# A change to a kernel

A Trainium2 kernel in raw Bass. Each change is traced through the code before it is run; then its result is given, and at the end why.

## The inputs

From the reference program:

~~~python
D_MODEL = 1024
BATCH = 1
SEQ = 128
DEPTH = 1
DEC_BATCH = 1
DEC_SEQ = 2048
PAST_LEN = 128
GRID_W = 64
D_HYENA = 512
D_RET = 512
N_RET_HEADS = 4
RET_HEAD_DIM = D_RET // N_RET_HEADS
RET_CHUNK = 128
SHORT_CONV = 3
FILTER_EMB = 33
FILTER_HIDDEN = 64
N_EXPERTS = 16
EC_CAPACITY_FACTOR = 2
D_EXPERT = 1024
ROPE_BASE = 10000.0
EPS = 1e-6
IN_COLS = 3 * D_HYENA + 4 * D_RET + 2 * D_MODEL
kernel_name = "hybrid_hyena_retention_ec_dit_step"
F32 = jnp.float32
~~~

The reference program's inputs, by name, type and shape:

~~~text
x_prompt: float32 [1, 128, 1024]
x_sample: float32 [1, 2048, 1024]
state_ret_fwd: float32 [1, 1, 4, 128, 128]
state_ret_bwd: float32 [1, 1, 4, 128, 128]
c: float32 [1, 1024]
c_ctx: float32 [1024]
w_mod: float32 [1, 1024, 6144]
b_mod: float32 [1, 6144]
norm1_g: float32 [1, 1024]
w_in: float32 [1, 1024, 5632]
hy_conv_w: float32 [1, 3, 1536]
hy_conv_b: float32 [1, 1536]
hy_f_w1: float32 [1, 33, 64]
hy_f_b1: float32 [1, 64]
hy_f_freq: float32 [1, 64]
hy_f_w2: float32 [1, 64, 64]
hy_f_b2: float32 [1, 64]
hy_f_w3: float32 [1, 64, 1024]
hy_decay: float32 [1, 1024]
hy_bias: float32 [1, 512]
ret_decay_fwd: float32 [1, 4]
ret_decay_bwd: float32 [1, 4]
ret_gn_g: float32 [1, 512]
w_hy_o: float32 [1, 512, 1024]
w_ret_o: float32 [1, 512, 1024]
w_out: float32 [1, 1024, 1024]
norm2_g: float32 [1, 1024]
w_router: float32 [1, 1024, 16]
w_e_gate: float32 [1, 16, 1024, 1024]
w_e_up: float32 [1, 16, 1024, 1024]
w_e_down: float32 [1, 16, 1024, 1024]
norm_f_g: float32 [1024]
~~~

## The kernel

This version passes the check below. Parts that the changes do not touch are left out, as marked.

~~~python
import numpy as np
import concourse.bass as bass
from concourse import mybir
from contextlib import ExitStack
F32 = mybir.dt.float32
I32 = mybir.dt.int32
BF16 = mybir.dt.bfloat16
F32R = mybir.dt.float32r
ALU = mybir.AluOpType
ACT = mybir.ActivationFunctionType
AX = mybir.AxisListType
P = 128
DM = 1024
KT = DM // P
LAT, CTX = 2048, 128
NLAT = LAT // P
NT = NLAT + 1
# ... lines 18 to 20 left out
HEADS, HD = 4, 128
NE, CAP, CCAP = 16, 2 * LAT // 16, 2 * CTX // 16
# ... lines 23 to 29 left out
        self.sem = sem
        self.steps, self.k, self.next = list(steps), len(steps), 0
        assert len(set(self.steps)) == self.k
    def give(self, eng):
        eng.sem_inc(self.sem, 2 * self.k)
    def at(self, rnd, step):
        return (rnd + 2) * self.k + self.steps.index(step) + 1
    def inc(self, step):
        assert self.steps[self.next % self.k] == step, (self.steps[self.next % self.k], step)
        self.next += 1
        return self.sem, 1
# ... lines 41 to 55 left out
    sb = lambda n, sh, dt=F32: ctx.enter_context(nc.sbuf_tensor(f"{phase}_{n}", sh, dt))
    pb = lambda n, sh: ctx.enter_context(nc.psum_tensor(f"{phase}_{n}", sh, F32))
# ... lines 58 to 61 left out
HAD = 16
def had(sp, *sems):
    for each in sems:
        for sem in each if isinstance(each, list) else [each]:
            sp.sem_inc(sem, HAD)
def retire(sp, s):
    for sem in s["last"]:
        sp.sem_clear(sem)
def take(v, k):
    return bass.ds(v, k)
# ... lines 72 to 149 left out
def phase_filters(nc, d, s):
# ... lines 151 to 156 left out
    with ExitStack() as ctx:
        sb, pb, sem, counted = makers(nc, ctx, s, "filters")
# ... lines 159 to 185 left out
        bank = pb("bank1", [P, 8, 512])
# ... lines 187 to 193 left out
        AL = counted("act_layer", ["a0", "a1", "a2", "a3", "a4", "s0", "a5", "s1", "a6", "s2", "a7", "s3", "a8", "s4",
# ... lines 195 to 197 left out
        PR, AR, GR = counted("pe_mod_row", ["row"]), counted("act_mod_row", ["row"]), counted("pool_mod_row", ["row"])
# ... lines 199 to 242 left out
                sp.wait_ge(GR.sem, GR.at(CH - 1, "row"))
# ... lines 244 to 270 left out
                    pe.wait_ge(AR.sem, AR.at(t - 1, "row"))
# ... lines 272 to 322 left out
                        pe.wait_ge(GR.sem, GR.at(3, "row"))
                        pe.wait_ge(AR.sem, AR.at(4, "row"))
# ... lines 325 to 368 left out
                    act.wait_ge(PR.sem, PR.at(t - 2, "row"))
                    act.activation(parts[:, t % 2, :], pm, ACT.Copy).then_inc(*AM.inc("parts"))
                def mod_row(t):
                    act.wait_ge(PR.sem, PR.at(t, "row"))
# ... lines 373 to 474 left out
                    g.wait_ge(AR.sem, AR.at(t, "row"))
                    g.tensor_tensor(mrow[:, cut], mrow[:, cut], bmod[:, cut], ALU.add).then_inc(*GR.inc("row"))
def layout(x):
# ... lines 478 to 505 left out
    gate, up = (x[n][0].reshape(NE, KT, P, KT, P).transpose(0, 3, 2, 1, 4).reshape(NE, KT, P, DM)
# ... lines 507 to 511 left out
    sb = lambda n, sh, dt=F32: ctx.enter_context(nc.sbuf_tensor(n, sh, dt))
    return {
        "own": [], "last": [], "stack": ExitStack(), "last_stack": ExitStack(),
        "ident": sb("ident", [P, P]),
# ... lines 516 to 541 left out
    act.activation(y, a, ACT.Exp, scale=-1.0).then_inc(done_a, 1)
    act.wait_ge(done_v, 2)
    act.activation(r, w, ACT.Ln).then_inc(done_a, 1)
def phase_tokens(nc, d, s):
    with ExitStack() as ctx:
        sb, pb, sem, counted = makers(nc, ctx, s, "tokens")
# ... lines 548 to 550 left out
        ssq = sb("ssq", [P, 2])
        rstd = sb("rstd", [P, 2])
        eps = sb("eps", [P, 1])
        xn = sb("xn", [P, DM])
        hT = sb("hT", [P, KT, P])
# ... lines 556 to 575 left out
        tp = pb("tp", [P, KT * P])
# ... lines 577 to 597 left out
        VB = counted("dve_back", ["qc", "qs1", "qs2", "q", "kc", "ks1", "ks2", "k",
                                         "s0", "s1", "s2", "s3"])
        GB = counted("pool_back", ["vzf", "vzb", "gs"])
        LOOP = NLAT - 2
        with nc.Block() as block:
# ... lines 603 to 668 left out
            def _(pe):
                PF.give(pe)
                PB.give(pe)
                def front(t, h):
                    pe.wait_ge(AF.sem, AF.at(t, "xn"))
                    pe.wait_ge(AF.sem, AF.at(t - 1, "h3"))
                    pe.wait_ge(VF.sem, VF.at(t - 1, "h7"))
                    for k in range(KT):
                        mm = pe.transpose(tp[:, P * k:P * k + P], xn[:, P * k:P * k + P], s["ident"][:])
                    mm.then_inc(*PF.inc("xT"))
# ... lines 679 to 721 left out
            def _(act):
# ... lines 723 to 731 left out
                def front(t, h, cond, k):
# ... lines 733 to 739 left out
                    act.wait_ge(VF.sem, VF.at(t, "rstd"))
# ... lines 741 to 744 left out
                    for m in range(KT // 2):
                        act.activation(hT[:, m, :], tp[:, P * m:P * m + P], ACT.Identity,
                                       bias=s["shift1"][:, m, cond:cond + 1], scale=s["scale1"][:, m, cond:cond + 1])\
# ... lines 748 to 782 left out
            def _(v):
# ... lines 784 to 789 left out
                def front(t, h, cond, k):
                    v.wait_ge(PF.sem, PF.at(t, "xT"))
                    v.wait_ge(hst, 16 * t + HAD)
                    v.wait_ge(AF.sem, AF.at(t - 1, "high"))
                    for m in range(KT // 2, KT):
                        v.tensor_scalar(hT[:, m, :], tp[:, P * m:P * m + P], s["scale1"][:, m, cond:cond + 1],
                                        s["shift1"][:, m, cond:cond + 1], ALU.mult, ALU.add).then_inc(*VF.inc(f"h{m}"))
                    v.wait_ge(AF.sem, AF.at(t, "high"))
                    v.wait_ge(VF.sem, VF.at(t, "h7"))
                    v.wait_ge(PB.sem, PB.at(t - 2, "g"))
                    v.tensor_tensor(hl[:, h].rearrange("p a b -> p (a b)"), hT[:].rearrange("p a b -> p (a b)"),
                                    hh[:, h].rearrange("p a b -> p (a b)").bitcast(F32), ALU.subtract)\
                     .then_inc(*VF.inc("low"))
                def norm(t, h):
                    v.wait_ge(AF.sem, AF.at(t, "sqrt"))
                    v.reciprocal(rstd[:, h:h + 1], rstd[:, h:h + 1]).then_inc(*VF.inc("rstd"))
                def turn(t, h, k, n, name):
                    v.wait_ge(PB.sem, PB.at(t, name))
                    if n == 0:
                        v.wait_ge(rld[h], 16 * (k + 1))
                    v.wait_ge(PB.sem, PB.at(t - 1, "kvb" if n else "qkT"))
                    v.wait_ge(VB.sem, VB.at(t, "q") if n else VB.at(t - 1, "k"))
                    heads = lambda a: a.rearrange("p (e c) -> p e c", e=HEADS)
                    v.tensor_tensor(heads(cosm[:]), heads(pq[n][:]),
                                    rope[:, h, 2 * n, :].unsqueeze(1).broadcast_to([P, HEADS, P]), ALU.mult)\
                     .then_inc(*VB.inc(name + "c"))
                    part = lambda a: a.rearrange("p (e g u c) -> p e g u c", e=HEADS, g=2, u=2)
                    sin = rope[:, h, 2 * n + 1, :].rearrange("p (g u c) -> p g u c", g=2, u=2)
                    for u in range(2):
                        v.tensor_tensor(part(sinm[:])[:, :, :, u, :], part(pq[n][:])[:, :, :, 1 - u, :],
                                        sin[:, :, u, :].unsqueeze(1).broadcast_to([P, HEADS, 2, 32]), ALU.mult)\
                         .then_inc(*VB.inc(f"{name}s{u + 1}"))
                    v.wait_ge(VB.sem, VB.at(t, name + "s2"))
                    v.tensor_tensor(qk[:, n, :], cosm[:], sinm[:], ALU.add).then_inc(*VB.inc(name))
# ... lines 824 to 859 left out
            def _(g):
# ... lines 861 to 863 left out
                def back(t, h, k):
                    g.wait_ge(AB.sem, AB.at(t, "v"))
                    g.wait_ge(PB.sem, PB.at(t - 1, "kvb"))
                    for n, name in enumerate(("vzf", "vzb")):
                        g.tensor_tensor(vz[:, n, :].rearrange("p (e c) -> p e c", e=HEADS),
                                        vs[:, h, :].rearrange("p (e c) -> p e c", e=HEADS),
                                        zeta[:, 4 * n:4 * n + 4].unsqueeze(2).broadcast_to([P, HEADS, P]), ALU.mult)\
                         .then_inc(*GB.inc(name))
                    g.wait_ge(AB.sem, AB.at(t, "silu"))
                    g.tensor_tensor(gs[:, h, :], gs[:, h, :], gn[:], ALU.mult).then_inc(*GB.inc("gs"))
# ... lines 874 to 882 left out
def phase_hyena_in(nc, d, s):
    GR = N2 // 4
    NB = len(COLUMNS)
    with ExitStack() as ctx:
        sb, pb, sem, counted = makers(nc, ctx, s, "hyin")
# ... lines 888 to 924 left out
        AZ = counted("act_z", sum([zs[m] + [f"c{m}"] for m in range(3)], []))
# ... lines 926 to 934 left out
        with nc.Block() as block:
# ... lines 936 to 975 left out
            def _(pe):
# ... lines 977 to 979 left out
                def turn(i, g):
                    if g < 2:
                        pe.wait_ge(VT.sem, VT.at(i - 1, f"T{GR - 1}" if g else "TC"))
                    else:
                        pe.wait_ge(VT.sem, VT.at(i, f"T{g - 2}"))
                    if g == 0:
                        pe.wait_ge(VC.sem, VC.at(i, "u"))
                    if g == GR:
                        pe.transpose(pt[:, 0, 0:P], u[:, LAT:TOK], s["ident"][:]).then_inc(*PT.inc("TC"))
                        return
                    for q in range(2):
                        at = K1 * (4 * g + 2 * q)
                        mm = pe.transpose(pt[:, g % 2, P * q:P * q + P], u[:, at:at + P], s["ident"][:])
                    mm.then_inc(*PT.inc(f"T{g}"))
# ... lines 994 to 1004 left out
                for i in range(CB):
                    for m in range(3):
                        slot = (3 * i + m) % 2
# ... lines 1008 to 1027 left out
            def _(act):
# ... lines 1029 to 1031 left out
                def split(i, m):
                    slot = (3 * i + m) % 2
# ... lines 1034 to 1058 left out
                for i in range(CB):
                    for m in range(3):
# ... lines 1061 to 1077 left out
                        act.activation(c[:, m % 2, 1:ZW - 1], z[:, 1:ZW - 1], ACT.Identity,
                                       bias=conv[:, i:i + 1, m, 3], scale=conv[:, i:i + 1, m, 1]).then_inc(*AZ.inc(f"c{m}"))
# ... lines 1080 to 1083 left out
            def _(v):
# ... lines 1085 to 1087 left out
                def split(i, m):
                    slot = (3 * i + m) % 2
# ... lines 1090 to 1093 left out
                def turned(i, g):
                    if g == GR:
                        v.wait_ge(PT.sem, PT.at(i, "TC"))
                        v.wait_ge(cst, 16 * i + HAD)
                        v.tensor_copy(uc[:], pt[:, 0, 0:P]).then_inc(*VT.inc("TC"))
                        return
                    v.wait_ge(PT.sem, PT.at(i, f"T{g}"))
                    v.wait_ge(PS.sem, PS.at(i, f"S{g - 2}") if g >= 2 else PS.at(i - 1, f"S{g + GR - 2}"))
                    v.tensor_copy(ut[:, g % 2, :], pt[:, g % 2, 0:256]).then_inc(*VT.inc(f"T{g}"))
# ... lines 1103 to 1144 left out
def phase_middle(nc, d, s):
# ... lines 1146 to 1151 left out
    with ExitStack() as ctx:
        sb, pb, sem, counted = makers(nc, ctx, s, "middle")
# ... lines 1154 to 1169 left out
        pr = sb("pr", [P, 4, 512])
# ... lines 1171 to 1187 left out
        rstd = sb("rstd5", [P, 2, HEADS])
# ... lines 1189 to 1192 left out
        bank = pb("bank4", [P, 8, 512])
        pk, pu, pq = bank[:, 0:2, :], bank[:, 2:4, :], bank[:, 4, :]
        pS, pO, pY = bank[:, 5, :], bank[:, 6, :], bank[:, 7, :]
        py, pcr, pcy = bank[:, 0:4, :], bank[:, 0:2, :], bank[:, 4, :]
# ... lines 1197 to 1215 left out
        VB = counted("dve_norm", [f"st{e}" for e in range(HEADS)] + ["spare"] + [f"mv{e}" for e in range(HEADS)] +
                   ["rstd"] + [f"n{e}" for e in range(HEADS)] + ["y"])
# ... lines 1218 to 1223 left out
        with nc.Block() as block:
# ... lines 1225 to 1302 left out
            def _(pe):
                for steps in (PS, PB, PF, PO, PY, PH):
                    steps.give(pe)
                def front(t):
                    m = t % SL
                    pe.wait_ge(ldp[m], 48 * (t // SL + 1))
                    for b in range(2):
                        rows = slice(64 * b, 64 * b + 64)
                        pe.wait_ge(AS.sem, AS.at(t - 1, f"k{b}"))
                        mm = pe.matmul(pk[:, b, :], tg[rows, m, P:2 * P], ks[rows, m, :], start=True, stop=True)
                    mm.then_inc(*PS.inc("k"))
                    for b in range(2):
                        rows = slice(64 * b, 64 * b + 64)
                        pe.wait_ge(VS.sem, VS.at(t - 1, f"a{b}"))
                        mm = pe.matmul(pu[:, b, :], tg[rows, m, 0:P], us[rows, m, :], start=True, stop=True)
                    mm.then_inc(*PS.inc("u"))
                def back(t):
                    m = t % SL
                    pe.wait_ge(VS.sem, VS.at(t, "a1"))
                    pe.wait_ge(AB.sem, AB.at(t - 1, "q"))
                    for b in range(2):
                        rows = slice(64 * b, 64 * b + 64)
                        mm = pe.matmul(pq[rows, :], tg[:, m, 256 + 64 * b:320 + 64 * b], a[:, t % 2, b, :],
                                       start=True, stop=True)
                    mm.then_inc(*PB.inc("q"))
# ... lines 1328 to 1354 left out
                def turn(r):
                    pe.wait_ge(VB.sem, VB.at(r, "y"))
                    pe.wait_ge(AY.sem, AY.at(r - 1, "yT"))
                    for e in range(HEADS):
                        cut = slice(P * e, P * e + P)
                        mm = pe.transpose(pY[:, cut], y[:, r % 2, cut], s["ident"][:])
                    mm.then_inc(*PY.inc("yT"))
# ... lines 1362 to 1407 left out
            def _(act):
                for steps in (AS, AB, AD, AY):
                    steps.give(act)
                def front(t):
                    act.wait_ge(PS.sem, PS.at(t, "k"))
                    for b in range(2):
                        act.wait_ge(VS.sem, VS.at(t - 2, f"a{b}"))
                        act.activation(kk[:, t % 2, b, :], pk[:, b, :], ACT.Copy).then_inc(*AS.inc(f"k{b}"))
                def back(t):
                    act.wait_ge(stp[t % 2], 16 * (t // 2) + HAD)
                    act.wait_ge(PB.sem, PB.at(t, "q"))
                    act.activation(q[:, t % 2, :], pq[:], ACT.Copy).then_inc(*AB.inc("q"))
# ... lines 1420 to 1423 left out
                def std(r):
                    act.wait_ge(VB.sem, VB.at(r, "mv3"))
                    act.activation(rstd[:, r % 2, :], mv[:, r % 2, :, 1], ACT.Sqrt, bias=eps[:]).then_inc(*AD.inc("std"))
                def copy(r):
                    h = r % 2
                    act.wait_ge(PY.sem, PY.at(r, "yT"))
                    act.wait_ge(st[h], 16 * (r // 2) + HAD)
                    act.activation(yT[:, h].rearrange("p a b -> p (a b)"), pY[:], ACT.Copy).then_inc(*AY.inc("yT"))
                    act.wait_ge(AY.sem, AY.at(r, "yT"))
                    act.dma_start(d["yret"][:, :, take(chunk(r) * P, P)], yT[:, h]).then_inc(st[h], 16)
                front(0)
                act.wait_ge(ldc, 32)
                act.activation(dec[:], lg[:], ACT.Exp, scale=float(P)).then_inc(cs, 1)
                for n in range(2):
                    for e in range(HEADS):
                        act.activation(xi[:, n, e, :], dist[:, 2 + n, :], ACT.Exp,
                                       scale=lg[:, 4 * n + e:4 * n + e + 1]).then_inc(cs, 1)
                act.wait_ge(cv, 8)
                act.activation(mask[:], mask[:], ACT.Exp).then_inc(ca, 1)
# ... lines 1443 to 1456 left out
            def _(v):
# ... lines 1458 to 1480 left out
                def norm(r):
                    m, h = r % SL, r % 2
                    v.wait_ge(AD.sem, AD.at(r, "std"))
                    v.reciprocal(rstd[:, h, :], rstd[:, h, :]).then_inc(*VB.inc("rstd"))
                    v.wait_ge(VB.sem, VB.at(r, "rstd"))
                    v.wait_ge(PY.sem, PY.at(r - 2, "yT"))
                    for e in range(HEADS):
                        cut = slice(P * e, P * e + P)
                        v.tensor_scalar(on[:, h, cut], pO[:, cut], mv[:, h, e, 0:1], rstd[:, h, e:e + 1],
                                        ALU.subtract, ALU.mult).then_inc(*VB.inc(f"n{e}"))
                    v.wait_ge(VB.sem, VB.at(r, "n3"))
                    v.tensor_tensor(y[:, h, :], on[:, h, :], gs[:, m, :], ALU.mult).then_inc(*VB.inc("y"))
                def hyena(i, groups):
# ... lines 1494 to 1496 left out
                    v.wait_ge(sty[h], 16 * (i // 2) + HAD)
# ... lines 1498 to 1507 left out
                for e in range(HEADS):
                    v.scalar_tensor_tensor(mask[:, e, :], dist[:, 1, :], lg[:, 4 + e:5 + e], mask[:, e, :],
                                           ALU.mult, ALU.add).then_inc(cv, 1)
                v.wait_ge(ca, 1)
                v.tensor_tensor(mask[:], mask[:], s["ident"][:].unsqueeze(1).broadcast_to([P, HEADS, P]), ALU.add)\
# ... lines 1513 to 1516 left out
                for r in range(ROUNDS):
# ... lines 1518 to 1526 left out
                    if r == DONE + 1:
                        v.wait_ge(cpe, 1)
                        for n, (x, k) in enumerate(((0, 0), (1, 1), (0, 1), (1, 0))):
                            v.tensor_tensor(pr[:, n, :], pcr[:, x, :], kc[:, k, :], ALU.mult).then_inc(cdv, 1)
                        v.wait_ge(cdv, 4)
                        v.tensor_tensor(pr[:, 0, :], pr[:, 0, :], pr[:, 1, :], ALU.subtract).then_inc(cdv, 1)
                        v.wait_ge(cdv, 5)
                        v.tensor_tensor(pr[:, 1, :], pr[:, 2, :], pr[:, 3, :], ALU.add).then_inc(cdv, 1)
# ... lines 1535 to 1548 left out
            def _(g):
# ... lines 1550 to 1553 left out
                def front(r):
                    m, h = r % SL, r % 2
                    g.wait_ge(ld[m], 80 * (r // SL) + (48 if r == NLAT else 80))
                    g.wait_ge(PO.sem, PO.at(r - 2, "o"))
                    for n, name in enumerate(("qf", "qb")):
                        g.tensor_tensor(qx[:, h, n, :], qkT[:, m, 0, :], xi[:, n].rearrange("p e c -> p (e c)"),
                                        ALU.mult).then_inc(*GF.inc(name))
# ... lines 1561 to 1575 left out
def phase_merge(nc, d, s):
    HC = KT // 2
    NB, BW = len(BLOCKS), BLOCKS[0][1]
    ROUNDS = 2 * NB
    with ExitStack() as ctx:
        sb, pb, sem, counted = makers(nc, ctx, s, "merge")
# ... lines 1582 to 1587 left out
        hT = sb("hT6", [P, 4, 2, BW])
# ... lines 1589 to 1593 left out
        gate = sb("gate", [P, 2, 2, BW])
# ... lines 1595 to 1597 left out
        py = pb("py6", [P, 2, 2, 512])
# ... lines 1599 to 1611 left out
        def last(steps, r, name, c):
            return steps.at(r, f"{name}{c - 2}") if c >= 2 else steps.at(r - 1, f"{name}{c + HC - 2}")
        with nc.Block() as block:
            @block.sync
            def _(sp):
                had(sp, st)
                def load_h(r, k):
# ... lines 1619 to 1621 left out
                    sp.dma_start(hT[:, k, :, 0:n], d["hT"][:, 2 * k:2 * k + 2, at:at + n]).then_inc(hld[k], 16)
# ... lines 1623 to 1678 left out
                for h in range(2):
                    sp.wait_ge(st[h], 16 * ROUNDS * HC // 2 + HAD)
                retire(sp, s)
            @block.tensor
            def _(pe):
                PS.give(pe)
                def body(r, half, n):
                    for c in range(HC):
                        p = c % 2
                        for j in range(2):
                            name = names[j]
                            pe.wait_ge(g_dve, 2 * (HC * half + c) + j + 1)
                            pe.wait_ge(AS.sem, last(AS, r, name, c))
# ... lines 1692 to 1698 left out
                        for j in range(2):
                            pe.wait_ge(VS.sem, last(VS, r, "ab"[j], c))
# ... lines 1701 to 1711 left out
            def _(act):
                for steps in (AS, AH, AY):
                    steps.give(act)
                def split_h(r, k):
# ... lines 1716 to 1718 left out
                    act.activation(hh[:, 2 * k:2 * k + 2, 0:n], hT[:, k, :, 0:n], ACT.Copy).then_inc(*AH.inc(f"h{k}"))
# ... lines 1720 to 1748 left out
                for r in range(ROUNDS):
# ... lines 1750 to 1753 left out
                    for c in range(HC):
                        for j in range(2):
                            act.wait_ge(VS.sem, last(VS, r, "ab"[j], c))
                            act.wait_ge(PS.sem, PS.at(r, f"{names[j]}{c}"))
                            act.activation(gate[:, c % 2, j, 0:n], pg[:, c % 2, j, 0:n], ACT.Sigmoid)\
# ... lines 1759 to 1775 left out
            def _(v):
                for steps in (VS, VH, VY):
                    steps.give(v)
                def split_h(r, k):
                    n = BLOCKS[r % NB][1]
                    v.wait_ge(AH.sem, AH.at(r, f"h{k}"))
                    v.tensor_tensor(hl[:, 2 * k:2 * k + 2, 0:n], hT[:, k, :, 0:n], hh[:, 2 * k:2 * k + 2, 0:n].bitcast(F32),
# ... lines 1783 to 1814 left out
                for r in range(ROUNDS):
# ... lines 1816 to 1819 left out
                    for c in range(HC):
# ... lines 1821 to 1834 left out
                        v.wait_ge(st[p], r * 32 + (16 * (c // 2) + HAD))
                        v.tensor_tensor(m[:, p, 0:n], py[:, p, 0, 0:n], gate[:, p, 0, 0:n], ALU.mult)\
# ... lines 1837 to 1839 left out
                        v.tensor_tensor(part[:, p, 0:n], py[:, p, 1, 0:n], gate[:, p, 1, 0:n], ALU.mult)\
                         .then_inc(*VS.inc(f"b{c}"))
                        v.wait_ge(VS.sem, VS.at(r, f"b{c}"))
                        v.tensor_tensor(m[:, p, 0:n], m[:, p, 0:n], part[:, p, 0:n], ALU.add)\
# ... lines 1844 to 1847 left out
ROW = DM + NE
def phase_out(nc, d, s):
    LOOP = NLAT - 2
    with ExitStack() as ctx:
        sb, pb, sem, counted = makers(nc, ctx, s, "out")
# ... lines 1853 to 1855 left out
        wr = sb("w_router", [P, KT, NE])
        gate = sb("gate1", [P, 2, DM])
        scale = sb("scale2", [P, 2, DM])
        shift = sb("shift2", [P, 2, DM])
        gn = sb("gn2", [P, DM])
        mh = sb("mT_high", [P, 2, KT, P], F32R)
        ml = sb("mT_low", [P, 2, KT, P], F32R)
        mT = sb("mT", [P, 2, KT, P])
# ... lines 1864 to 1870 stand in the diff
        mx = sb("mx", [P, 2])
        ex = sb("ex", [P, 2, NE])
# ... lines 1873 to 1879 stand in the diff
        w_act, w_dve = sem("w_high_ready"), sem("w_split")
        mld = [sem(f"ld_m{h}") for h in range(2)]
        ld = [sem(f"ld_t{h}") for h in range(2)]
        xst = [sem(f"st_x{h}") for h in range(2)]
        rst = [sem(f"st_row{h}") for h in range(2)]
        cv = sem("consts6")
        PF = counted("pe_proj", ["o"])
# ... lines 1887 to 1894 stand in the diff
                had(sp, xst, rst)
                def load(t, h, at):
                    sp.wait_ge(VF.sem, VF.at(t - 2, "low"))
                    sp.dma_start(mT[:, h], d["merged"][:, :, take(at, P)]).then_inc(mld[h], 16)
                def load_x(t, h, k):
                    sp.wait_ge(VB.sem, VB.at(t - 2, "h2a"))
                    sp.wait_ge(xst[h], 16 * k + HAD)
                    sp.dma_start(x[:, h, :], d["xs"][take(t, 1)]).then_inc(ld[h], 16)
                def stores(t, h, k, more):
# ... lines 1904 to 1917 stand in the diff
                load(1, 1, P)
                sp.dma_start(wr[:], d["w_router"]).then_inc(ldw, 16)
                sp.dma_start(gn[:], d["norm2_g"].partition_broadcast(P)).then_inc(ldw, 16)
                for n in range(2):
                    for dst, col in ((gate, 2), (shift, 3), (scale, 4)):
                        sp.dma_start(dst[:, n, :], d["mod"][n:n + 1, DM * col:DM * col + DM].partition_broadcast(P))\
# ... lines 1924 to 1927 left out
                with sp.Fori(0, LOOP // 2, 1) as i:
# ... lines 1929 to 1931 left out
                for t in range(LOOP + 1, NT + 1):
                    if t < NT:
                        stores(t, t % 2, t // 2, t + 2 < NT)
                    store_row(t - 1, (t - 1) % 2)
                for h in range(2):
                    sp.wait_ge(xst[h], 16 * ((NT + 1 - h) // 2) + HAD)
                    sp.wait_ge(rst[h], 16 * ((NT + 1 - h) // 2) + HAD)
                retire(sp, s)
            @block.tensor
            def _(pe):
                PF.give(pe)
                PB.give(pe)
                PR.give(pe)
# ... lines 1945 to 1951 stand in the diff
                            if q % 2 == 0:
                                pe.wait_ge(w_dve, 4 * j + q // 2 + 1)
                            mm = product(pe, po[:, h, cols], (mh[:, h, q, :], ml[:, h, q, :]), (wh[:, q, cols], wl[:, q, cols]),
                                         q == 0, q == KT - 1)
                    mm.then_inc(*PF.inc("o"))
                def turn(t, h):
                    pe.wait_ge(VB.sem, VB.at(t, "h2"))
# ... lines 1959 to 1972 stand in the diff
                front(1, 1, 0)
                turn(0, 0)
                with pe.Fori(0, LOOP // 2, 1) as i:
                    for h in range(2):
# ... lines 1977 to 1988 stand in the diff
                AF.give(act)
                AR.give(act)
                act.wait_ge(cv, 1)
                def front(t, h, k):
                    act.wait_ge(mld[h], 16 * (k + 1))
# ... lines 1994 to 2031 stand in the diff
                    v.wait_ge(AF.sem, AF.at(t, "high"))
                    v.tensor_tensor(ml[:, h].rearrange("p a b -> p (a b)"), mT[:, h].rearrange("p a b -> p (a b)"), mh[:, h].rearrange("p a b -> p (a b)").bitcast(F32),
                                    ALU.subtract).then_inc(*VF.inc("low"))
                VF.give(v)
                VR.give(v)
                front(0, 0)
                for j, (c, k) in enumerate(PIECES):
                    v.wait_ge(w_act, j + 1)
                    v.tensor_tensor(wl[:, k:k + 2, c:c + 512], w[:, k:k + 2, c:c + 512],
                                    wh[:, k:k + 2, c:c + 512].bitcast(F32), ALU.subtract).then_inc(w_dve, 1)
                front(1, 1)
                v.wait_ge(ldw, 16 * 8)
# ... lines 2044 to 2088 stand in the diff
NS = len(STREAM)
LEAD = 2
RINGS = {"gu": 4, "d": 4}
STAGES = {"gu": 4, "d": KT}
CUT = DM // 4
def place(name):
# ... lines 2095 to 2098 left out
def phase_experts(nc, d, s):
    DIGITS = 15
    with ExitStack() as ctx:
        sb, pb, sem, counted = makers(nc, ctx, s, "experts")
# ... lines 2103 to 2107 left out
        pos, slot = lay[:, 0:3, :], lay[:, 3:5, :].rearrange("p a b -> p (a b)")
# ... lines 2109 to 2119 left out
        below = sb("below", [P, NLAT, CAP], BF16)
# ... lines 2121 to 2125 left out
        xs = sb("xg", [P, 3, ROW])
# ... lines 2127 to 2138 left out
        rms = sb("final_rms", [P, NT + 3])
# ... lines 2140 to 2148 left out
        bank = pb("bank9", [P, 8, 512])
        pg, pu, pd, pcx, px = bank[:, 0, :], bank[:, 1, :], bank[:, 2:6, :], bank[:, 6, :], bank[:, 7, :]
        pr, pi = bank[:, 2:4, :], bank[:, 7, SLOTS:SLOTS + 8]
# ... lines 2152 to 2159 left out
        RB = counted("dve_bits", ["cand", "bit", "count", "ml", "mc", "step", "thr"])
# ... lines 2161 to 2170 left out
        AX, VX = (counted(f"{n}_xT", [f"x{k}" for k in range(KT)]) for n in ("act", "dve"))
# ... lines 2172 to 2174 left out
        VM = counted("dve_below", [f"m{n}" for n in range(NLAT)] + ["mc"])
# ... lines 2176 to 2178 left out
        LOOP = NE - 2
        LAST = NE - 1
        BATCHES = [(0, 5), (5, 9), (9, 14), (14, NT)]
# ... lines 2182 to 2187 left out
        AF = counted("act_final", [n for b, (t0, t1) in enumerate(BATCHES) for n in [f"sq{t}" for t in range(t0, t1)] + [f"std{b}"]] +
                     ["r0", "r1", "r2", "rstd"])
        VF = counted("dve_final", ["one", "eps", "cid"] + [n for b, (t0, t1) in enumerate(BATCHES)
                                                          for n in [f"inv{b}"] + [f"y{t}" for t in range(t0, t1)]] +
# ... lines 2192 to 2196 left out
        SQUARES = {2: (0, 2), 3: (2, 5), 4: (5, 8), 5: (8, 11), 6: (11, 14), 7: (14, NT)}
        SCALED = {3: 0, 5: 1, 6: 2, 7: 3}
        def final(e):
            return isinstance(e, int) and e == LAST
        def tile_out(t):
            return d["y_sample"][t * P:t * P + P, :] if t < NLAT else d["y_prompt"]
        def experts(eng, body):
            with eng.Fori(0, LOOP // 2, 1) as i:
                for h in range(2):
                    body(i * 2 + h, h, i, True, True)
            for e in range(LOOP, NE):
                body(e, e % 2, e // 2, e + 1 < NE, e + 2 < NE)
        def ahead(e, at):
            return (e, at) if at < NS else (e + 1, at - NS)
        def back(e, kind, n):
            return (e, named(kind, n)) if n >= 0 else (e - 1, named(kind, n + COUNT[kind]))
        with nc.Block() as block:
            @block.sync
            def _(sp):
                sp.dma_start(band[:], d["band"]).then_inc(ldb, 16)
                for dst, src in ((seg, d["seg"]), (caps[:], d["caps"]), (slot[:], d["slot"])):
# ... lines 2218 to 2221 left out
                def loads(e):
                    for at, name in enumerate(STREAM):
                        kind, n = place(name)
                        j = n % STAGES[kind]
                        r, freed = back(e, kind, n - STAGES[kind])
# ... lines 2227 to 2229 left out
                        sp.dma_start(raw[kind][:, j:j + 1, :], d["w_stream"][take(e * NS + at, 1)].rearrange("e p c -> p e c"))\
                          .then_inc(rld[kind][j], 16)
                with sp.Fori(0, NE, 1) as e:
                    loads(e)
                sp.wait_ge(PW.sem, PW.at(NE - 1, "context"))
                retire(sp, s)
            @block.tensor
            def _(pe):
# ... lines 2238 to 2244 left out
                pe.transpose(pr[:, 0, 3 * P:4 * P], spread, s["ident"][:]).then_inc(*Q1.inc("prob"))
# ... lines 2246 to 2266 left out
                def turn(q, to):
                    for n, (at, m) in enumerate(GROUPS):
                        mm = pe.transpose(to[:, at:at + m], xs[0:m, n, P * q:P * q + P], s["ident"][0:m, 0:m])
                    mm.then_inc(*PX.inc(f"x{q}"))
# ... lines 2271 to 2284 left out
                def down(e, f):
                    w, j = f % RINGS["d"], f % 2
                    high, low = wh["d"], wl["d"]
                    first, last = f == 0, f == KT - 1
# ... lines 2289 to 2336 left out
            def _(act):
# ... lines 2338 to 2341 left out
                def split(e, at):
# ... lines 2343 to 2346 left out
                    act.wait_ge(PW.sem, PW.at(*back(e, kind, n - RINGS[kind])))
# ... lines 2348 to 2353 left out
                def turned(e, h, q, src):
                    act.wait_ge(PX.sem, PX.at(e, f"x{q}"))
                    act.activation(xh[:, h, q, :], src[:, 0:SLOTS], ACT.Copy).then_inc(*AX.inc(f"x{q}"))
# ... lines 2357 to 2366 left out
                def roots(b):
                    t0, t1 = BATCHES[b]
                    act.wait_ge(AF.sem, AF.at(0, f"sq{t1 - 1}"))
                    act.wait_ge(VF.sem, VF.at(0, "eps"))
                    act.activation(rms[:, t0:t1], rms[:, t0:t1], ACT.Sqrt, bias=eps[:]).then_inc(*AF.inc(f"std{b}"))
# ... lines 2372 to 2375 left out
                def body(e, h, k, one, two):
# ... lines 2377 to 2405 left out
                    if final(e):
                        for n, (at, m) in enumerate(GROUPS):
                            act.wait_ge(VF.sem, VF.at(0, f"s{n}"))
                            act.wait_ge(AF.sem, AF.at(0, f"r{n - 1}" if n else "std3"))
                            act.activation(junk[0:m, :], ye[0:m, n, :], ACT.Square, scale=DM ** -0.5,
                                           accum_out=rms[0:m, NT + n:NT + n + 1]).then_inc(*AF.inc(f"r{n}"))
                        act.wait_ge(AF.sem, AF.at(0, "r2"))
                        act.activation(rms[:, NT:NT + 3], rms[:, NT:NT + 3], ACT.Sqrt, bias=eps[:]).then_inc(*AF.inc("rstd"))
                experts(act, body)
            @block.vector
            def _(v):
# ... lines 2417 to 2427 left out
                v.tensor_copy(arr[:, 2, 0:P:8], s["aff"][:, NLAT, :]).then_inc(*R0.inc("ac"))
                v.wait_ge(ldb, 16)
                v.tensor_tensor(spread.rearrange("p (e g) -> p e g", g=8), s["aff"][:, NLAT, :].unsqueeze(2).broadcast_to([P, NE, 8]),
                                band[:].unsqueeze(1).broadcast_to([P, NE, 8]), ALU.mult).then_inc(*R0.inc("as"))
                v.wait_ge(Q1.sem, Q1.at(0, "prob"))
                v.tensor_copy(prob[:].rearrange("p a b -> p (a b)"), pr[:, 0, 0:3 * P]).then_inc(*R0.inc("prob"))
# ... lines 2434 to 2443 left out
                for i in range(DIGITS):
# ... lines 2445 to 2449 left out
                    for n, src in enumerate((flat_l, few[:])):
                        for j in range(3):
                            mm = v.tensor_scalar(passing[n][j], src, cand[:, n, j:j + 1].bitcast(F32), 0.0, ALU.is_ge, ALU.add,
                                                 accum_out=cnt[:, 3 * n + j:3 * n + j + 1])
                    mm.then_inc(*RB.inc("count"))
                    v.wait_ge(QB.sem, QB.at(i, "sum"))
                    for n, (name, cap) in enumerate((("ml", CAP), ("mc", CCAP))):
                        v.tensor_scalar(met[:, n, :], pi[:, 3 * n:3 * n + 3], float(cap), 0.0, ALU.is_ge, ALU.add,
                                        accum_out=digit[:, n:n + 1]).then_inc(*RB.inc(name))
# ... lines 2459 to 2465 left out
                for n, name in enumerate(("gl", "gc")):
                    v.tensor_scalar(parts(over, n), parts(prob, n), t(n), 0.0, ALU.is_gt, ALU.add,
                                    accum_out=cnt[:, n:n + 1]).then_inc(*R1.inc(name))
# ... lines 2469 to 2489 left out
                v.tensor_tensor(tie[:], tie[:], over[:], ALU.add).then_inc(*R1.inc("sel"))
# ... lines 2491 to 2499 left out
                v.tensor_copy(pos[:].rearrange("p a b -> p (a b)"), pr[:, 1, 0:3 * P]).then_inc(*R1.inc("pos"))
# ... lines 2501 to 2523 left out
                def turned(e, h, q, src):
                    v.wait_ge(AX.sem, AX.at(e, f"x{q}"))
                    v.tensor_tensor(xl[:, h, q, :], src[:, 0:SLOTS], xh[:, h, q, :].bitcast(F32), ALU.subtract)\
                     .then_inc(*VX.inc(f"x{q}"))
                def keep(e, h):
# ... lines 2529 to 2535 left out
                    v.tensor_copy(vals[0:CCAP, h, 2:3], xs[0:CCAP, 2, take(e + DM, 1)]).then_inc(*VK.inc("v2"))
                def scaled(b):
                    t0, t1 = BATCHES[b]
# ... lines 2539 to 2618 left out
                        v.wait_ge(AF.sem, AF.at(0, "rstd"))
# ... lines 2620 to 2726 left out
~~~

## The check

Each version is built for the chip and then run in the instruction-level simulator with its race detector on. The run must end, and the outputs must be finite and agree with the reference within bounds. A version can fail by a data race, a semaphore race, a deadlock, NaN or inf, wrong values, a read of memory that it has not written, or a refusal by the build. The simulator fills memory that was never written with NaN and refuses most reads of bytes that still belong to an earlier tile.

## Change 1, to the kernel above

~~~diff
--- before.py
+++ after.py
@@ -1864,7 +1864,7 @@
         x = sb("x6", [P, 2, DM])
         t1 = sb("t1", [P, DM])
         junk = sb("junk6", [P, DM])
-        row = sb("row", [P, 2, ROW])
+        row = sb("row", [P, 3, ROW])
         hT = sb("h2T", [P, 2, KT, P])
         ssq = sb("ssq6", [P, 2])
         eps = sb("eps6", [P, 1])
@@ -1873,7 +1873,7 @@
         sm = sb("sm", [P, 2])
         po = pb("po", [P, 2, DM])
         tp = pb("tp6", [P, DM])
-        pr = pb("pr", [P, NE])
+        pr = pb("pr", [P, 2, 512])
         ldw = sem("ld_w6")
         PIECES = [(512 * j, k) for j in range(2) for k in range(0, KT, 2)]
         wld = [sem(f"ld_wout{j}") for j in range(len(PIECES))]
@@ -1887,8 +1887,10 @@
         PB, PR = counted("pe_turn", ["hT"]), counted("pe_router", ["r"])
         AF, VF = counted("act_m", ["high"]), counted("dve_m", ["low"])
         AB, AR = counted("act_rows", ["sq", "std", "hT"]), counted("act_router", ["ex"])
-        VB = counted("dve_rows", ["t1", "x", "rstd", "h2a", "h2", "hT"])
+        VA, VB = counted("dve_sums", ["t1", "x"]), counted("dve_rows", ["rstd", "h2a", "h2", "hT"])
         VR = counted("dve_router", ["mx", "rs", "aff", "row"])
+        def slot(t, h):
+            return 2 if isinstance(t, int) and t == NT - 1 else h
         with nc.Block() as block:
             @block.sync
             def _(sp):
@@ -1904,14 +1906,14 @@
                     at, ahead = (t * P, (t + 2) * P) if isinstance(t, int) else (sp.snap(t * P), sp.snap((t + 2) * P))
                     if more:
                         load(t + 2, h, ahead)
-                    sp.wait_ge(VB.sem, VB.at(t, "x"))
+                    sp.wait_ge(VA.sem, VA.at(t, "x"))
                     sp.dma_start(d["xacc"][take(at, P), :], x[:, h, :]).then_inc(xst[h], 16)
                     if more:
                         load_x(t + 2, h, k + 1)
                 def store_row(t, h):
                     at = t * P if isinstance(t, int) else sp.snap(t * P)
                     sp.wait_ge(VR.sem, VR.at(t, "row"))
-                    sp.dma_start(d["h2"][take(at, P), :], row[:, h, :]).then_inc(rst[h], 16)
+                    sp.dma_start(d["h2"][take(at, P), :], row[:, slot(t, h), :]).then_inc(rst[h], 16)
                 load(0, 0, 0)
                 for j, (c, k) in enumerate(PIECES):
                     sp.dma_start(w[:, k:k + 2, c:c + 512], d["w_out"][:, k:k + 2, c:c + 512]).then_inc(wld[j], 16)
@@ -1945,7 +1947,7 @@
                 def front(t, h, k):
                     pe.wait_ge(AF.sem, AF.at(t, "high"))
                     pe.wait_ge(VF.sem, VF.at(t, "low"))
-                    pe.wait_ge(VB.sem, VB.at(t - 2, "t1"))
+                    pe.wait_ge(VA.sem, VA.at(t - 2, "t1"))
                     for j in range(2):
                         cols = slice(512 * j, 512 * j + 512)
                         for q in range(KT):
@@ -1959,14 +1961,14 @@
                     pe.wait_ge(AB.sem, AB.at(t - 1, "hT"))
                     pe.wait_ge(VB.sem, VB.at(t - 1, "hT"))
                     for q in range(KT):
-                        mm = pe.transpose(tp[:, P * q:P * q + P], row[:, h, P * q:P * q + P], s["ident"][:])
+                        mm = pe.transpose(tp[:, P * q:P * q + P], row[:, slot(t, h), P * q:P * q + P], s["ident"][:])
                     mm.then_inc(*PB.inc("hT"))
                 def router(t, h):
                     pe.wait_ge(VB.sem, VB.at(t, "hT"))
                     pe.wait_ge(AB.sem, AB.at(t, "hT"))
-                    pe.wait_ge(AR.sem, AR.at(t - 1, "ex"))
+                    pe.wait_ge(AR.sem, AR.at(t - 2, "ex"))
                     for q in range(KT):
-                        mm = pe.matmul(pr[:], hT[:, h, q, :], wr[:, q, :], start=(q == 0), stop=(q == KT - 1))
+                        mm = pe.matmul(pr[:, h, 0:NE], hT[:, h, q, :], wr[:, q, :], start=(q == 0), stop=(q == KT - 1))
                     mm.then_inc(*PR.inc("r"))
                 front(0, 0, 0)
                 pe.wait_ge(ldw, 16 * 8)
@@ -1977,12 +1979,12 @@
                         front(i * 2 + (h + 2), h, i + 1)
                         router(i * 2 + h, h)
                         turn(i * 2 + (h + 1), 1 - h)
-                for t in range(LOOP, NT):
-                    if t + 2 < NT:
-                        front(t + 2, t % 2, (t + 2) // 2)
-                    router(t, t % 2)
-                    if t + 1 < NT:
-                        turn(t + 1, (t + 1) % 2)
+                front(NT - 1, 0, (NT - 1) // 2)
+                router(NT - 3, 0)
+                turn(NT - 2, 1)
+                router(NT - 2, 1)
+                turn(NT - 1, 0)
+                router(NT - 1, 0)
             @block.scalar
             def _(act):
                 AB.give(act)
@@ -1994,38 +1996,45 @@
                     act.wait_ge(PF.sem, PF.at(t - 2, "o"))
                     act.activation(mh[:, h].rearrange("p a b -> p (a b)"),
                                    mT[:, h].rearrange("p a b -> p (a b)"), ACT.Copy).then_inc(*AF.inc("high"))
-                def back(t, h, k, more):
-                    act.wait_ge(VB.sem, VB.at(t, "x"))
+                def norm(t, h):
+                    act.wait_ge(VA.sem, VA.at(t, "x"))
                     act.activation(junk[:], x[:, h, :], ACT.Square, scale=DM ** -0.5, accum_out=ssq[:, h:h + 1])\
                        .then_inc(*AB.inc("sq"))
                     act.wait_ge(AB.sem, AB.at(t, "sq"))
                     act.activation(ssq[:, h:h + 1], ssq[:, h:h + 1], ACT.Sqrt, bias=eps[:]).then_inc(*AB.inc("std"))
-                    if more:
-                        front(t + 2, h, k + 1)
+                def turned(t, h):
                     act.wait_ge(PB.sem, PB.at(t, "hT"))
                     act.wait_ge(PR.sem, PR.at(t - 2, "r"))
                     act.activation(hT[:, h, 0:4].rearrange("p a b -> p (a b)"), tp[:, 0:512], ACT.Copy)\
                        .then_inc(*AB.inc("hT"))
                 def router(t, h):
                     act.wait_ge(VR.sem, VR.at(t, "mx"))
-                    act.activation(ex[:, h, :], pr[:], ACT.Exp, bias=mx[:, h:h + 1], accum_out=sm[:, h:h + 1])\
+                    act.activation(ex[:, h, :], pr[:, h, 0:NE], ACT.Exp, bias=mx[:, h:h + 1], accum_out=sm[:, h:h + 1])\
                        .then_inc(*AR.inc("ex"))
                 front(0, 0, 0)
                 for j, (c, k) in enumerate(PIECES):
                     act.wait_ge(wld[j], 16)
                     act.activation(wh[:, k:k + 2, c:c + 512], w[:, k:k + 2, c:c + 512], ACT.Copy).then_inc(w_act, 1)
                 front(1, 1, 0)
-                back(0, 0, 0, True)
+                norm(0, 0)
+                front(2, 0, 1)
+                turned(0, 0)
                 with act.Fori(0, LOOP // 2, 1) as i:
                     for h in range(2):
-                        back(i * 2 + (h + 1), 1 - h, i + h, True)
+                        norm(i * 2 + (h + 1), 1 - h)
+                        front(i * 2 + (h + 3), 1 - h, i + h + 1)
+                        turned(i * 2 + (h + 1), 1 - h)
                         router(i * 2 + h, h)
-                for t in range(LOOP + 1, NT + 1):
-                    if t < NT:
-                        back(t, t % 2, t // 2, t + 2 < NT)
-                    router(t - 1, (t - 1) % 2)
+                norm(NT - 2, 1)
+                turned(NT - 2, 1)
+                norm(NT - 1, 0)
+                router(NT - 3, 0)
+                router(NT - 2, 1)
+                turned(NT - 1, 0)
+                router(NT - 1, 0)
             @block.vector
             def _(v):
+                VA.give(v)
                 VB.give(v)
                 v.memset(eps[:], EPS).then_inc(cv, 1)
                 def front(t, h):
@@ -2044,45 +2053,63 @@
                 v.scalar_tensor_tensor(scale[:], scale[:], 1.0, gn[:].unsqueeze(1).broadcast_to([P, 2, DM]),
                                        ALU.add, ALU.mult).then_inc(cv, 1)
                 v.wait_ge(cv, 2)
-                def back(t, h, k, n, more):
+                def total(t, h, k, n):
                     v.wait_ge(PF.sem, PF.at(t, "o"))
-                    v.tensor_tensor(t1[:], po[:, h, :], gate[:, n, :], ALU.mult).then_inc(*VB.inc("t1"))
+                    v.tensor_tensor(t1[:], po[:, h, :], gate[:, n, :], ALU.mult).then_inc(*VA.inc("t1"))
                     v.wait_ge(ld[h], 16 * (k + 1))
-                    v.wait_ge(VB.sem, VB.at(t, "t1"))
-                    v.tensor_tensor(x[:, h, :], x[:, h, :], t1[:], ALU.add).then_inc(*VB.inc("x"))
+                    v.wait_ge(VA.sem, VA.at(t, "t1"))
+                    v.tensor_tensor(x[:, h, :], x[:, h, :], t1[:], ALU.add).then_inc(*VA.inc("x"))
+                def norm(t, h, k, n):
                     v.wait_ge(AB.sem, AB.at(t, "std"))
                     v.reciprocal(ssq[:, h:h + 1], ssq[:, h:h + 1]).then_inc(*VB.inc("rstd"))
-                    v.wait_ge(rst[h], 16 * k + HAD)
+                    if slot(t, h) < 2:
+                        v.wait_ge(rst[h], 16 * k + HAD)
                     v.wait_ge(VB.sem, VB.at(t, "rstd"))
-                    v.scalar_tensor_tensor(row[:, h, 0:DM], x[:, h, :], ssq[:, h:h + 1], scale[:, n, :],
+                    v.scalar_tensor_tensor(row[:, slot(t, h), 0:DM], x[:, h, :], ssq[:, h:h + 1], scale[:, n, :],
                                            ALU.mult, ALU.mult).then_inc(*VB.inc("h2a"))
                     v.wait_ge(VB.sem, VB.at(t, "h2a"))
-                    v.tensor_tensor(row[:, h, 0:DM], row[:, h, 0:DM], shift[:, n, :], ALU.add).then_inc(*VB.inc("h2"))
-                    if more:
-                        front(t + 2, h)
+                    v.tensor_tensor(row[:, slot(t, h), 0:DM], row[:, slot(t, h), 0:DM], shift[:, n, :], ALU.add).then_inc(*VB.inc("h2"))
+                def turned(t, h):
                     v.wait_ge(PB.sem, PB.at(t, "hT"))
                     v.wait_ge(PR.sem, PR.at(t - 2, "r"))
                     v.tensor_copy(hT[:, h, 4:8].rearrange("p a b -> p (a b)"), tp[:, 512:DM]).then_inc(*VB.inc("hT"))
+                def largest(t, h):
+                    v.wait_ge(PR.sem, PR.at(t, "r"))
+                    v.tensor_reduce(mx[:, h:h + 1], pr[:, h, 0:NE], AX.X, ALU.max, negate=True).then_inc(*VR.inc("mx"))
                 def router(t, h):
-                    v.wait_ge(PR.sem, PR.at(t, "r"))
-                    v.tensor_reduce(mx[:, h:h + 1], pr[:], AX.X, ALU.max, negate=True).then_inc(*VR.inc("mx"))
                     v.wait_ge(AR.sem, AR.at(t, "ex"))
                     v.reciprocal(sm[:, h:h + 1], sm[:, h:h + 1]).then_inc(*VR.inc("rs"))
                     v.wait_ge(VR.sem, VR.at(t, "rs"))
                     v.tensor_scalar(s["aff"][:, take(t, 1), :].squeeze(1) if isinstance(t, int) else
                                     s["aff"][:, take(t, 1), :], ex[:, h, :], sm[:, h:h + 1], None, ALU.mult)\
                      .then_inc(*VR.inc("aff"))
-                    v.tensor_scalar(row[:, h, DM:ROW], ex[:, h, :], sm[:, h:h + 1], None, ALU.mult)\
+                    v.tensor_scalar(row[:, slot(t, h), DM:ROW], ex[:, h, :], sm[:, h:h + 1], None, ALU.mult)\
                      .then_inc(*VR.inc("row"))
-                back(0, 0, 0, 0, True)
+                total(0, 0, 0, 0)
+                norm(0, 0, 0, 0)
+                front(2, 0)
+                turned(0, 0)
                 with v.Fori(0, LOOP // 2, 1) as i:
                     for h in range(2):
-                        back(i * 2 + (h + 1), 1 - h, i + h, 0, True)
+                        total(i * 2 + (h + 1), 1 - h, i + h, 0)
+                        norm(i * 2 + (h + 1), 1 - h, i + h, 0)
+                        front(i * 2 + (h + 3), 1 - h)
+                        turned(i * 2 + (h + 1), 1 - h)
+                        largest(i * 2 + h, h)
                         router(i * 2 + h, h)
-                for t in range(LOOP + 1, NT + 1):
-                    if t < NT:
-                        back(t, t % 2, t // 2, int(t == NLAT), t + 2 < NT)
-                    router(t - 1, (t - 1) % 2)
+                last, k = NT - 1, (NT - 1) // 2
+                total(last - 1, 1, k - 1, 0)
+                norm(last - 1, 1, k - 1, 0)
+                total(last, 0, k, 1)
+                turned(last - 1, 1)
+                largest(last - 2, 0)
+                norm(last, 0, k, 1)
+                router(last - 2, 0)
+                largest(last - 1, 1)
+                router(last - 1, 1)
+                turned(last, 0)
+                largest(last, 0)
+                router(last, 0)
 SLOTS = CAP + CCAP
 GROUPS = [(0, P), (P, P), (CAP, CCAP)]
 STREAM = ["g0", "u0"] + sum([[f"g{f}", f"u{f}", f"d{f - 1}"] for f in range(1, KT)], []) + [f"d{KT - 1}"]
~~~

### Trace

**1. The diff, hunk by hunk.**
- `row` grows from 2 to 3 slots of ROW = 1040 fp32 (SBUF).
- `pr` changes from `[P, NE]` to `[P, 2, 512]` (PSUM).
- VB is split: a new counter VA holds t1, x; VB keeps rstd, h2a, h2, hT. `slot(t, h)` gives 2 only for the int t = 16.
- Sync: xacc stores wait on VA; `store_row` reads `slot`.
- PE: `front` waits VA; `turn` reads `slot`; `router` writes `pr[:, h, 0:NE]` and waits AR of t-2 instead of t-1; the tail is unrolled.
- ACT: `back` becomes `norm`, `front`, `turned`; `ex` reads `pr[:, h]`; the tail is reordered.
- DVE: VA.give; `back` becomes `total`, `norm`, `turned`; `largest` is taken out of `router`; the rst wait is skipped for slot 2; the tail is reordered.

**2. Space.** PSUM: `po` is 2*1024*4 = 8 KiB, `tp` 4 KiB, `pr` now 2*512*4 = 4 KiB. The sum is 16 KiB, exactly the partition's eight banks. `po` and `tp` fill whole banks, so allocated in that order `pr` starts at 12 KiB and each half is one bank. The tensor list around these names is printed except lines 1853-1855; another phase's `bank9` takes all 8 banks by itself, so no PSUM tensor persists into that phase. SBUF growth is 4160 bytes. The printed phase buffers come to about 89 KiB, and `w`, `wh`, `wl` at 32 KiB each would bring about 185 KiB, under the roughly 208 KiB that the Trainium skill's SBUF page gives. The unseen persistent tensors prevent an exact total.

**3. Counters: does any builder assertion in `inc` fire?** NT = 17, LOOP = 14.
- DVE prologue: total(0) t1, x; norm(0) rstd, h2a, h2; turned(0) hT. The loop does total and norm for t = 1..14, largest and router for 0..13.
- DVE tail, VA: x and t1 of 15, then 16. VB: rstd, h2a, h2 (15), hT (15), rstd, h2a, h2 (16), hT (16). VR: mx (14), rs, aff, row (14), the same for 15, then 16.
- ACT AB: sq, std, hT for 15, then 16; AR: ex 14, 15, 16.

Each sequence is cyclic in its own list. `VA.give(v)` gives 2*2 = 4, and `at(-2, "t1")` = 1 and `at(-1, "t1")` = 3 are both covered. Every printed use of t1 and x has moved to VA; `load_x` still waits for h2a in VB, where it remains. The asserts hold.

**4. Loop indices.** ACT loop front is `front(i*2 + (h + 3), 1 - h, i + h + 1)`. At i = 0, h = 0: t = 3, slot 1, k = 1 = 3//2. At i = 3, h = 1: t = 10, slot 0, k = 5. At i = 6, h = 1: t = 16, slot 0, k = 8. DVE's front runs over the same t. PE fronts 2..15 in the loop and 16 in the tail. Each of AF, VF, PF gets 17 rounds. Tail totals use k = 7 for t = 15 and k = 8, n = 1 for t = 16, as `t // 2` and `int(t == NLAT)` gave.

**5. Is `pr` reused too early with AR of t-2?** router(14) writes half 0, last used by t = 12. Its readers are largest(12) on DVE and ex(12) on ACT. ex(12) waits `VR.at(t, "mx")`, so `AR.at(12, "ex")` means both reads are complete. router(15) writes half 1 while half 0 may be read: a different bank, hence no collision by the PSUM page's bank rule, and `start` clears bits only in its own bank. Within a half, ACT reads only after mx, so DVE and ACT do not meet there. This closes.

**6. The small buffers `mx`, `ex`, `sm` under the looser wait.** ex(t) overwrites `ex[:, h]` and `sm[:, h]`, read by row(t-2). It waits VR mx(t), whose count includes row(t-1) and so row(t-2). mx(t) overwrites a value read by ex(t-2); DVE's router(t-2) waited AR for it earlier in the same stream. `hT[:, h]` is rewritten only after `PR.at(t - 2, "r")` on both engines. These are ordered.

**7. Tail: is there a cycle?**
- PE: front(16), router(14), turn(15), router(15), turn(16), router(16).
- ACT: norm(15), turned(15), norm(16), router(14), router(15), turned(16), router(16).
- DVE: total(15), norm(15), total(16), turned(15), largest(14), norm(16), router(14), largest(15), router(15), turned(16), largest(16), router(16).

norm(15) on DVE needs std(15), first on ACT, and rst[1] at 16*7+16, seven stores whose last is row 13, produced in the loop. total(16) needs PF 16: front(16) waits only AF, VF 16 and VA t1(14), all from the loop. It also needs ld[0] at 16*9; load_x(16) waits h2a(14) and eight even xacc stores, none depending on the tail. turned(15) needs turn(15), which follows router(14), whose needs hT(14) and ex(12) are loop work. ACT norm(16) needs x(16), issued before DVE turned(15). DVE norm(16) needs std(16), which ACT reaches after turned(15). ACT router(14) needs mx(14), issued ahead of DVE norm(16). router(15) on PE needs both hT(15) and ex(13). turn(16) needs h2(16). ACT router(15) needs mx(15), which needs PE router(15); turned(16) needs turn(16) and r(14). Every arrow leads backwards, so no cycle.

**8. Does total(16), moved up, overwrite something live?** `t1` is shared. x(15) reads it, then norm(15) on DVE waits std(15), and ACT's sq(15) waited `VA.at(15, "x")`, so x(15) is complete before t1(16) is written. `x[:, 0]` was reloaded only after h2a(14) and the xacc store of 14. sq(16) overwrites `ssq[:, 0]` after x(16), which follows that load and so h2a(14). `junk` belongs to ACT alone, and std(15) waited for sq(15). No collision appears.

**9. Row slot 2 and the skipped rst wait.** `row[:, 2, 0:DM]` is written by norm(16), first h2a and then h2 behind waits. turn(16) reads it after `VB.at(16, "h2")`. Columns DM:ROW are written by router(16), and `store_row(16)` waits for `VR.at(t, "row")`; the whole slot is then written, with h2(16) before turn(16), router(16) and row(16). Nothing else uses slot 2. In the loop t is a register with a maximum of 14, so the h fallback is right; `store_row(t - 1, ...)` at t = 17 passes the int 16. Same name and bytes throughout.

**10. Can removing that wait create a semaphore race on rst[0]?** Stores of row 14 and row 16 may now be in flight together, the danger that the DMA page describes for intermediate counts. The intermediate wait was `16 * 8 + HAD`, and it is gone. The remaining one is `16 * ((NT + 1 - h) // 2) + HAD` = 16*9+16, which needs all nine even stores plus the initial 16. Only the full set meets it. Every earlier rst[0] wait came before store 14 was issued: norm(14) waits for seven stores, 16*7+16, and row(14) follows norm(14).

**11. VB counts in the tail.** PE waits hT(15) at 17*4+4 = 72, and rstd(16) is increment 73. Both come from DVE, whose queue the skill gives as strict FIFO. std(16) waits on nothing from hT(15), so the order rests on that queue; FIFO alone would not state completion order, but the following DRAIN text says the next op does not start until the pipe empties, with an earlier start only if it is not held. Besides, largest(14) and a semaphore wait lie between the two, and consecutive increments of one counter occur throughout (h2a's predecessor aside, aff and row). The printed wait that an overtaking increment would meet is PE's for hT(15) at 72, so the order of the queue is needed there.

**12. Weighing.** No certain fault was found. The riskiest access is the store from `row[:, 2]` sharing rst[0] with row 14; the final wait for 16*9+16 closes it. Residual risk is the full PSUM and the queue-ordered VB increments. The forecast is a pass.

Verdict before the run: it passes the check (chance of passing: 88 in 100).

### Result

The version passed the check. It also gave the right result on a Trainium2 chip.

## Why change 1 passed

A near version failed with a data race:

~~~text
PsumBankConflict: PSUM bank conflict (core 0): PE WRITE(out_pr) and the earlier Activation READ(out_pr) both use PSUM bank 6, partitions 0-31, and nothing orders them: the earlier instruction is Activation instruction #853 and engine PE is only synchronized with Activation instructions through #852.
Prior Instruction I-11750 : ACT Activation wait:S[out_dve_router]>=R[Activation_tmp_11747] out=[dt.float32@out_ex_set:[[32, 128], [1, 16]], dt.float32@out_sm_set:[[2, 128], [1, 1]]] in=[dt.float32@out_pr_set:[[32, 128], [1, 16]], dt.float32@out_mx_set:[[2, 128], [1, 1]], 1, 0] func=ActivationFunctionType.Exp  update:S[out_act_router]++1
[cut]
~~~

From that version to this one (the hunks that bear on the fault; 6 others are left out):

~~~diff
--- before.py
+++ after.py
@@ -1874,5 +1874,5 @@
         po = pb("po", [P, 2, DM])
         tp = pb("tp6", [P, DM])
-        pr = pb("pr", [P, 2, NE])
+        pr = pb("pr", [P, 2, 512])
         ldw = sem("ld_w6")
         PIECES = [(512 * j, k) for j in range(2) for k in range(0, KT, 2)]
@@ -1967,5 +1969,5 @@
                     pe.wait_ge(AR.sem, AR.at(t - 2, "ex"))
                     for q in range(KT):
-                        mm = pe.matmul(pr[:, h, :], hT[:, h, q, :], wr[:, q, :], start=(q == 0), stop=(q == KT - 1))
+                        mm = pe.matmul(pr[:, h, 0:NE], hT[:, h, q, :], wr[:, q, :], start=(q == 0), stop=(q == KT - 1))
                     mm.then_inc(*PR.inc("r"))
                 front(0, 0, 0)
@@ -2008,5 +2010,5 @@
                 def router(t, h):
                     act.wait_ge(VR.sem, VR.at(t, "mx"))
-                    act.activation(ex[:, h, :], pr[:, h, :], ACT.Exp, bias=mx[:, h:h + 1], accum_out=sm[:, h:h + 1])\
+                    act.activation(ex[:, h, :], pr[:, h, 0:NE], ACT.Exp, bias=mx[:, h:h + 1], accum_out=sm[:, h:h + 1])\
                        .then_inc(*AR.inc("ex"))
                 front(0, 0, 0)
@@ -2073,5 +2076,5 @@
                 def largest(t, h):
                     v.wait_ge(PR.sem, PR.at(t, "r"))
-                    v.tensor_reduce(mx[:, h:h + 1], pr[:, h, :], AX.X, ALU.max, negate=True).then_inc(*VR.inc("mx"))
+                    v.tensor_reduce(mx[:, h:h + 1], pr[:, h, 0:NE], AX.X, ALU.max, negate=True).then_inc(*VR.inc("mx"))
                 def router(t, h):
                     v.wait_ge(AR.sem, AR.at(t, "ex"))
~~~

`router` on PE now waits only for `AR.at(t - 2, "ex")`, so the `Exp` of t-1 may still be reading its half of `pr` while PE writes the half for t. The halves must therefore lie in different banks. `pr = pb("pr", [P, 2, 512])` ensures this: each half is 512 * 4 = 2048 bytes, one whole bank. Reuse of the same half is ordered by the wait for t-2, and that `Exp` itself follows `mx`, so both readers have finished.

The near version had `pb("pr", [P, 2, NE])`: two halves of 64 bytes, both in one bank. Its message names `PE WRITE(out_pr)` against `Activation READ(out_pr)`, both in bank 6, with PE synchronized through #852 while the read is #853. The 16-column read is the `Exp` of `router`. That PE was writing the other half is likely, because the wait covers t-2 but not t-1.

The deciding rule is in the Trainium skill's PSUM page and the message alike: two engines may not touch one bank and quadrant unordered. The page adds that accesses at disjoint columns of the bank collide too. The kernel before the change had one `pr` of `NE` columns, protected by `AR.at(t - 1, "ex")`.

The `row` and `slot` edits came in the same step but do not touch the named pair. The wider `pr` alone was not run.

The trace in hindsight. The forecast was right. Step 5 decided it: it sets the t-2 wait against the two halves and closes on "a different bank", with step 2 showing that `pr` starts at 12 KiB, each half a bank. Recounted, 8 + 4 + 4 KiB is 16 KiB, and bank 6 in the message agrees with that start. Step 7 is inexact in one place: it says that `front(16)` waits only for AF, VF and VA, but PE's `front` also has `pe.wait_ge(w_dve, 4 * j + q // 2 + 1)`. DVE raises `w_dve` in full before its loop, so the conclusion of no cycle stands.

Step 12 names the `rst[0]` store as the riskiest access, though the near run broke at the banks of `pr`. The result settles the doubts about PSUM and SBUF space and the tail order. Steps 2 and 7 lean partly on left-out lines: the persistent tensors and the Sync loop.

To carry over. When a PSUM tile is split in two and its reuse wait is loosened from t-1 to t-2, check that each half fills its own 2 KiB bank. Disjoint columns within one bank do not keep a PE write clear of another engine's read.
